# A change to a kernel

A Trainium2 kernel in Tile for eight cores. Each change is traced through the code before it is run; then its result is given, and at the end why.

## The inputs

From the reference program:

~~~python
D_MODEL = 1024
BATCH = 1
SEQ = 512
DEPTH = 1
CHUNK = 64
EPS = 1e-6
GMLP_BLOCK = 128
GMLP_GROUPS = 4
GMLP_GROUP_DIM = 128
GMLP_WIDTH = GMLP_GROUPS * GMLP_GROUP_DIM
HG_HEADS = 8
HG_DK = 128
HG_DV = D_MODEL // HG_HEADS
HG_WIDTH = HG_HEADS * HG_DK
HG_VWIDTH = HG_HEADS * HG_DV
N_BRANCH = 2
D_FF = 4 * D_MODEL
IN_SPLITS = (GMLP_WIDTH, GMLP_WIDTH, HG_WIDTH, HG_WIDTH, HG_VWIDTH, HG_VWIDTH, D_MODEL, D_MODEL)
IN_COLS = sum(IN_SPLITS)
DEPTH_2 = 2
N_A = DEPTH_2 // 2
N_B = DEPTH_2 - N_A
N_HEADS = 16
HEAD_DIM = D_MODEL // N_HEADS
CONV_W = 3
D_FF_2 = 2816
Q_BLOCK = 128
_drawn_inputs = setup_float32
def setup_float32(seed=0):
    out = dict(first_inputs(seed))
    for name, value in second_inputs(seed + 1).items():
        if name != "x":
            out[name + "_2"] = value
    return out
def setup_float32(seed=0):
    import zlib
    import numpy as np
    out = dict(_drawn_inputs(seed))
    spreads = {}
    factors = {'gmlp_ln_g': 3.265,
     'gmlp_ln_b': 8.0,
     'gmlp_bs': 2.757,
     'hg_norm_g': 2.942,
     'attn_norm_2': 3.383,
     'ffn_norm_2': 5.384,
     'kv_norm_2': 28.985,
     'k_norm_2': 31.997,
     'q_norm_2': 27.439}
    for name, (base, spread) in spreads.items():
        noise = np.random.default_rng([zlib.crc32(name.encode()), seed]).standard_normal(out[name].shape)
        drawn = base * np.exp(spread * noise) if base else spread * noise
        out[name] = __import__('jax').numpy.asarray(drawn.astype(out[name].dtype))
    for name, factor in factors.items():
        out[name] = (out[name] * factor).astype(out[name].dtype)
    return out
def setup_inputs():
    return {k: jnp.asarray(v).astype(jnp.bfloat16) for k, v in setup_float32(0).items()}
~~~

## The kernel

This version passes the check below. Parts that the changes do not touch are left out, as marked.

~~~python
import concourse.bass as bass
from concourse import mybir
F32 = mybir.dt.float32
F16 = mybir.dt.float16
BF = mybir.dt.bfloat16
ACT = mybir.ActivationFunctionType
OP = mybir.AluOpType
AX = mybir.AxisListType
RG = [list(range(8))]
ALL8 = ("core_a", "core_b", "hbm")
EPS = 1e-6
def input_shard_spec():
    return {
        "gmlp_ln_g": (None, ALL8),
        "gmlp_ln_b": (None, ALL8),
        "gmlp_ws": (None, ("core_a", "core_b"), None, None),
        "gmlp_bs": (None, ("core_a", "core_b"), None),
        "w_up_a": (None, None, ALL8),
        "w_up_b": (None, None, ALL8),
        "w_out": (None, None, ALL8),
        "norm_ffn": (None, ALL8),
        "w_ff1": (None, None, ALL8),
# ... lines 23 to 33 left out
SEGS = ((0, 256), (256, 256))
def kernel(tc, ins, outs):
    from contextlib import ExitStack
    with ExitStack() as es:
        Kern(tc, ins, outs[0], es).build()
def weave(lag, a, b):
    for _ in range(lag):
        next(a, None)
    live = [a, b]
# ... lines 43 to 49 left out
    def __init__(self, i, t0, W, prev):
        self.i, self.t0, self.W, self.prev = i, t0, W, prev
        self.NT, self.NC = W // 128, W // 32
        self.tiles = range(t0 // 128, (t0 + W) // 128)
class Kern:
    def __init__(self, tc, ins, out, es):
        self.tc, self.nc, self.ins, self.out, self.es = tc, tc.nc, ins, out, es
        self.uid = 0
        op = lambda n, **k: es.enter_context(tc.tile_pool(name=n, bufs=1, **k))
        self.cp, self.wp, self.agp, self.rot = op("const"), op("weights"), op("ag"), op("rot")
        self.pp = op("ps", space=bass.MemoryType.PSUM)
    def id(self):
        self.uid += 1
        return self.uid
    def a(self, s, shape, dt, name):
        return self.ap_.tile(shape, dt, name="%s_%d" % (name, s.i))
    def r2(self, s, shape, dt, tag):
        return self.ap_.tile(shape, dt, name="%s_%d" % (tag, self.id()), tag=tag, bufs=len(SEGS))
    def xt(self, s):
        return self.rot.tile([128, s.W], F32, name="xres_%d" % self.id(), tag="xres", bufs=5)
    def r(self, shape, dt, tag="t"):
        n = 1
        for d in shape[1:]:
            n *= d
        by = n * mybir.dt.size(dt)
        cls, bufs = ("w2k", 8) if by > 1024 else ("w1k", 24) if by > 512 else ("w5h", 8) if by > 64 else ("tiny", 24)
        return self.rot.tile(shape, dt, name="%s_%d" % (tag, self.id()), tag=cls, bufs=bufs)
    def ps(self, shape, dt=F32):
        return self.pp.tile(list(shape), dt, name="ps_%d" % self.id(), tag="ps", bufs=7)
    def warm(self, n):
        for _ in range(n):
            self.mm(self.wps[:], self.idb[:], self.wrow[:], True, True)
    def mm(self, out, lhsT, rhs, start, stop):
        return self.nc.tensor.matmul(out, lhsT, rhs, start=start, stop=stop)
    def kmm(self, out, wfn, rfn, n):
        for j in range(n):
            self.mm(out, wfn(j), rfn(j), j == 0, j == n - 1)
    def act(self, out, in_, f, **kw):
        return self.nc.scalar.activation(out, in_, f, **kw)
    def tt(self, out, a, b, op, eng=None):
        return (eng or self.nc.vector).tensor_tensor(out, a, b, op)
    def stt(self, out, in0, s, in1, op0, op1):
        return self.nc.vector.scalar_tensor_tensor(out, in0, s, in1, op0, op1)
    def ts(self, out, in0, s1, op0, s2=None, op1=OP.bypass, eng=None):
        return (eng or self.nc.vector).tensor_scalar(out, in0, s1, s2, op0, op1)
    def agt(self, shape, dt, tag):
        pool = self.ap_ if tag in ("fin", "agm") else self.agp
        return pool.tile(shape, dt, name="%s_%d" % (tag, self.id()), tag=tag, bufs={"ag": 5, "fin": 4, "agm": 1}.get(tag, 2))
    def gather(self, s, srcs, stream):
        outs = [self.agt([src.shape[0], 8] + list(src.shape[1:]), dt, tag) for src, dt, tag in srcs]
        with self.tc.collective(replica_groups=RG, shared_outs=[o[:] for o in outs], sems=len(srcs), stream="%s%d" % (stream, s.i)) as cc:
            incs = [cc.remote_dma_broadcast_einops(o[:], src, remote_sem=sem, repeat="R p f -> S p R f")
                    for o, (src, _, _), sem in zip(outs, srcs, cc.sems)]
            for o, inc, sem in zip(outs, incs, cc.sems):
                cc.wait_inc(sem, inc, acquire=[o[:]])
        return outs
    def a2a(self, s, src, F, dt, tag):
        o = self.agt([128, 8, F], dt, tag)
        with self.tc.collective(replica_groups=RG, shared_outs=[o[:]], sems=1, stream="m%d" % s.i) as cc:
            (recv,) = cc.sems
            inc = cc.remote_dma_broadcast_einops(o[:], src, remote_sem=recv, rearrange="R p S f -> S p R f")
            cc.wait_inc(recv, inc, acquire=[o[:]])
        return o
    def later(self, src, shape, name, parts=None):
        t = self.wp.tile(shape, BF, name=name)
        for dst, sr in (parts(t) if parts else [(t[:], src)]):
            self.pending.append((t, dst, sr))
        return t
    def pump(self, n=1):
        for t, dst, src in self.pending[:n]:
            self.nc.vector.memset(dst[0:1, 0:1] if len(dst.shape) == 2 else dst[0:1, 0:1, 0:1], 0.0)
            self.nc.sync.dma_start(dst, src, allow_slow_non_contiguous=dst.shape[-1] < 16)
        del self.pending[:n]
    def table(self, name):
        self.nc.scalar.preload_act_table_set(name)
    def load(self, src, shape, name, pool=None):
        t = (pool or self.wp).tile(shape, BF, name=name)
        self.nc.sync.dma_start(t[:], src)
        return t
    def consts(self):
        nc, cp = self.nc, self.cp
        self.idf = cp.tile([128, 128], F32, name="idf")
# ... lines 132 to 134 left out
        self.nhalf = cp.tile([128, 8], F32, name="nhalf")
        nc.gpsimd.memset(self.nhalf[:], -0.5)
        self.epsc = cp.tile([128, 1], F32, name="epsc")
        nc.vector.memset(self.epsc[:], EPS)
        self.idb = cp.tile([128, 128], BF, name="idb")
        nc.vector.tensor_copy(self.idb[:], self.idf[:])
        self.idh = cp.tile([128, 128], F16, name="idh")
        nc.vector.tensor_copy(self.idh[:], self.idf[:])
        self.wrow = cp.tile([128, 512], BF, name="wrow")
        nc.gpsimd.memset(self.wrow[:], 1.0)
        self.wps = self.pp.tile([128, 512], F32, name="wps", tag="warm", bufs=1)
        self.c32 = cp.tile([128, 128], F32, name="c32")
        nc.vector.memset(self.c32[:], 32.0)
        self.id32 = cp.tile([128, 128], F32, name="id32")
        self.ts(self.id32[:], self.idf[:], 32.0, OP.mult)
        self.onesb = cp.tile([128, 128], BF, name="onesb")
        nc.vector.memset(self.onesb[:], 1.0)
        self.onerow = cp.tile([128, 256], F32, name="onerow")
        nc.vector.memset(self.onerow[:], 1.0)
    def consts2(self):
        nc, cp = self.nc, self.cp
        self.tri = cp.tile([128, 32], F32, name="tri")
        nc.gpsimd.memset(self.tri[:], 1.0)
        for r in range(4):
            s = slice(32 * r, 32 * r + 32)
            nc.gpsimd.affine_select(out=self.tri[s, :], in_=self.tri[s, :], compare_op=OP.is_ge, fill=0.0, base=0,
                                    pattern=[[1, 32]], channel_multiplier=-1)
        self.cmask = cp.tile([128, 128], BF, name="cmask")
        nc.gpsimd.memset(self.cmask[:], 0.0)
        nc.gpsimd.affine_select(out=self.cmask[:], in_=self.cmask[:], compare_op=OP.is_ge, fill=-1e30, base=0,
                                pattern=[[-1, 128]], channel_multiplier=1)
        self.blk = cp.tile([128, 128], BF, name="blk")
        nc.vector.memset(self.blk[:], 0.0)
        nc.vector.memset(self.blk[0:64, 0:64], 1.0)
        nc.vector.memset(self.blk[64:128, 64:128], 1.0)
        self.sel = cp.tile([2, 2, 128], F32, name="sel")
        nc.gpsimd.tensor_copy(self.sel[:], self.idf[0:2, 0:2].unsqueeze(2).to_broadcast([2, 2, 128]))
    def loads(self):
        nc, ins = self.nc, self.ins
        b1 = self.ap_
        gm8 = self.cp.tile([8, 128], BF, name="gm8")
        nc.scalar.dma_start(gm8[:], ins["norm_mix"][0, :].rearrange("(j p) -> j p", p=128))
        self.x4 = []
        for t in range(4):
            self.x4.append(self.load(ins["x"][0, 128 * t:128 * t + 128, :], [128, 1024], "x4_%d" % t, b1))
        pid = self.pid = nc.sync.partition_id()
        wi = ins["w_in"]
        def win(base, n, name):
            return self.load(wi[0, :, bass.ds(pid * n + base, n)].rearrange("(j p) n -> p j n", p=128), [128, 8, n], name, b1)
        self.wzf = win(2048, 128, "wzf")
        self.wzq = win(1024, 128, "wzq")
        self.wzi = win(3072, 128, "wzi")
        self.wzv = win(512, 64, "wzv")
        self.wzu = win(0, 64, "wzu")
        self.wzo = win(4096, 128, "wzo")
        self.wga = win(5120, 128, "wga")
        self.wgb = win(6144, 128, "wgb")
        p = self.ps((128, 8), BF)
        nc.tensor.transpose(p[:], gm8[:], self.idb[0:8, 0:8])
        self.g_mix = self.cp.tile([128, 8], F32, name="g_mix")
        nc.vector.tensor_copy(self.g_mix[:], p[:])
        vr = self.vr = self.cp.tile([64, 128], BF, name="vrow")
        nc.vector.memset(vr[:], 0.0)
        d = lambda r, n, src, c0=0, c1=128: nc.sync.dma_start(vr[r:r + n, c0:c1], src)
        d(0, 1, ins["hg_norm_g"][0:1, :])
        d(1, 1, ins["norm_ffn"][0:1, :])
        d(2, 1, ins["final_norm"][:].unsqueeze(0))
        d(3, 1, ins["attn_norm_2"][0:1, bass.ds(pid * 128, 128)])
        d(4, 2, ins["ffn_norm_2"][:, :])
        d(6, 3, ins["a_conv_2"][0])
        for m in range(3):
            n = 128 if m < 2 else 96
            d(9 + 6 * m, 6, ins["ffn_conv_2"][:, :, 128 * m:128 * m + n].rearrange("l i c -> (l i) c"), 0, n)
        d(27, 1, ins["kv_norm_2"][bass.ds(pid * 128, 128)].unsqueeze(0))
        d(28, 1, ins["attn_norm_2"][1:2, bass.ds(pid * 128, 128)])
        d(43, 1, ins["b_f_2"][:].unsqueeze(0), 0, 2)
        d(46, 1, ins["gmlp_ln_g"][0:1, :], 0, 64)
        d(47, 1, ins["gmlp_ln_b"][0:1, :], 0, 64)
        for h in range(2):
            d(44, 1, ins["k_norm_2"][:].unsqueeze(0), 64 * h, 64 * h + 64)
            d(45, 1, ins["q_norm_2"][0:1, :], 64 * h, 64 * h + 64)
        self.bsrow = b1.tile([64, 128], BF, name="bsrow")
        nc.sync.dma_start(self.bsrow[:], ins["gmlp_bs"][0, 0:1, :].to_broadcast([64, 128]))
        ws = self.ws = self.load(ins["gmlp_ws"][0, 0], [128, 128], "ws", b1)
        self.xown = self.load(ins["x"][0, :, bass.ds(pid * 128, 128)].rearrange("(t p) c -> p t c", p=128), [128, 4, 128], "xown", b1)
        self.wupa = self.load(ins["w_up_a"][0].rearrange("(j p) n -> p j n", p=64), [64, 8, 128], "wupa")
        self.wupb = self.std("w_up_b", 1024, 128)
        self.wout = self.std("w_out", 1024, 128)
        self.wff1 = self.std("w_ff1", 1024, 512)
        self.pending = []
        w2 = ins["w_ff2"][0].rearrange("(j p) n -> p j n", p=128)
        self.wff2 = self.later(None, [128, 4, 1024], "wff2", lambda t: [(t[:, 0:2], w2[:, 0:2]), (t[:, 2:4], w2[:, 2:4])])
        ai = ins["a_w_in_2"]
        self.wain = [self.later(ai[0, :, bass.ds(pid * 128 + 1024 * i, 128)].rearrange("(j p) n -> p j n", p=128), [128, 8, 128], "wain%d" % i) for i in range(3)]
        self.waout = self.later(ins["a_w_out_2"][0].rearrange("(j p) n -> p j n", p=128), [128, 8, 128], "waout")
        self.wup, self.wdn = [], []
        self.ffw(0)
    def loads1(self):
        nc, b1, vr, ws = self.nc, self.ap_, self.vr, self.ws
        p = self.ps((128, 64), BF)
        nc.tensor.transpose(p[:], vr[:], self.idb[0:64, 0:64])
        vc = self.cp.tile([128, 64], F32, name="vcol")
        nc.vector.tensor_copy(vc[:], p[:])
        c = lambda i, n=128: vc[0:n, i:i + 1]
        self.g_hg, self.g_ffn, self.g_fin = c(0), c(1), c(2)
        self.g_f = [c(4), c(5)]
        self.cv_a = [c(6 + i) for i in range(3)]
        self.cv_f = [[[c(9 + 6 * m + 3 * l + i) for i in range(3)] for m in range(3)] for l in range(2)]
        self.g_kvo, self.g_q1o = c(27), c(28)
        self.bf_c, self.kn_c = c(43, 2), c(44)
        self.qn_c = self.cp.tile([128, 1], F32, name="qn_c")
        self.ts(self.qn_c[:], c(45), 0.125, OP.mult)
        self.g_ffn_h = self.cp.tile([128, 1], F32, name="g_ffn_h")
        self.ts(self.g_ffn_h[:], c(1), 0.5, OP.mult)
        self.g_ffn_h = self.g_ffn_h[:]
        self.gfa = self.cp.tile([128, 1], F32, name="gfa")
        self.tt(self.gfa[:], c(2), c(3), OP.mult)
        wtp = self.ps((128, 128), BF)
        nc.tensor.transpose(wtp[:], ws[:], self.idb[:])
        self.wsT = b1.tile([128, 128], BF, name="wsT")
        nc.vector.tensor_copy(self.wsT[:], wtp[:])
        nc.vector.memset(self.wsT[64:128, 0:64], 0.0)
        rsp = self.ps((64, 128))
        self.mm(rsp[:], self.onesb[:, 0:64], self.wsT[:], True, True)
        self.ln_g = c(46, 64)
        self.lnD = b1.tile([64, 128], F32, name="lnD")
        self.stt(self.lnD[:], rsp[:], c(47, 64), self.bsrow[:], OP.mult, OP.add)
    def std(self, n, K, cols, pool=None):
        return self.load(self.ins[n][0].rearrange("(j p) n -> p j n", p=128), [128, K // 128, cols], "w_" + n, pool)
    def ffw(self, l):
        nc, pid = self.nc, self.pid
        fu, fd = self.ins["ffn_w_up_2"], self.ins["ffn_w_down_2"]
        self.wup.append([self.later(fu[l, :, bass.ds(pid * 352 + 2816 * i, 352)].rearrange("(j p) n -> p j n", p=128), [128, 8, 352], "wup%d%d" % (l, i)) for i in range(2)])
        self.wdn.append(self.later(None, [128, 3, 1024], "wdn%d" % l, lambda t: [
            (t[:, 0:2, :], fd[l, 0:256, :].rearrange("(j p) n -> p j n", p=128)), (t[0:96, 2, :], fd[l, 256:352, :])]))
    def loads2(self):
        nc, ins, pid = self.nc, self.ins, self.pid
        kv, qg = ins["w_kvf_2"], ins["b_w_qg_2"]
        ld = lambda src, n, c: self.later(src[:, bass.ds(pid * 128 + c, 128)].rearrange("(j p) n -> p j n", p=128), [128, 8, 128], n)
        raw = {"k": ld(kv, "wk", 0), "v": ld(kv, "wv", 1024), "q": ld(qg[0], "wq", 0), "g": ld(qg[0], "wg", 1024)}
        raw["f"] = self.later(kv[:, bass.ds(pid * 2 + 2048, 2)].rearrange("(j p) n -> p j n", p=128), [128, 8, 2], "wf")
        self.wbout = self.later(ins["b_w_out_2"][0].rearrange("(j p) n -> p j n", p=128), [128, 8, 128], "wbout")
        self.ffw(1)
        self.fw = raw
    def rpow(self, ss, add, w):
        r = self.r([128, w], F32, "rs_r")
        t = self.r([128, w], F32, "rs_t")
        self.ts(t[:], ss, add, OP.add)
        self.nc.gpsimd.tensor_tensor(r[:], t[:], self.nhalf[:, 0:w], OP.pow)
        return r
    def diag(self, s, r4):
        dg = self.r([128, s.NT, 128], F32, "diag")
        self.tt(dg[:], self.idf[:].unsqueeze(1).to_broadcast([128, s.NT, 128]), r4.unsqueeze(2).to_broadcast([128, s.NT, 128]), OP.mult)
        return dg
    def spread(self, s, dg):
        p = self.ps((128, s.W))
        self.mm(p[:], self.c32[:], dg[:].rearrange("p a b -> p (a b)"), True, True)
        return p
    def rb1(self, s):
        s.r4 = self.rpow(self.sums(s)[:], 1024 * EPS, s.NT)
    def rb2(self, s):
        s.dg = self.diag(s, s.r4[:])
    def rb3(self, s):
        p = self.spread(s, s.dg)
        s.rb = self.r([128, s.W], F32, "rbc")
        self.act(s.rb[:], p[:], ACT.Copy)
    def scaled_x(self, s, *gs):
        s.xg = []
        for g in gs:
            xg = self.r([128, s.W], F32, "xg")
            self.act(xg[:], s.x[:], ACT.Copy, scale=g)
            s.xg.append(xg)
    def send(self, s, mm, half, g, more=()):
        p = mm(s)
        yield
# ... lines 310 to 336 left out
    def sends(self, A, B, warm1, warm2, warm3, *args, **kw):
        a, b = self.send(A, *args, **kw), self.send(B, *args, **kw)
        next(a)
        next(a)
        self.warm(warm1)
        next(b)
        next(a, None)
        next(b)
        self.warm(warm2)
        next(b, None)
        self.warm(warm3)
    def wmm(self, w, src):
        def mm(s):
            p, rhs = self.ps((128, s.W)), src(s)
            self.kmm(p[:], lambda j: w[:, j, :], lambda j: rhs[:, j, :], 8)
            return p
        return mm
    def sums(self, s):
        ss = self.r([128, s.ss.shape[2]], F32, "st_sum")
        self.nc.vector.tensor_reduce(ss[:], s.ss[:].rearrange("p r t -> p t r"), axis=AX.X, op=OP.add)
        return ss
    def rs(self, s):
        p = self.ps((128, s.W))
        self.kmm(p[:], lambda j: self.idh[:], lambda j: s.o[:, j, :], 8)
        return p
    def b1_in(self, s):
        nc = self.nc
        ss = self.r([128, s.NT], F32, "ss1")
        for k, t in enumerate(s.tiles):
            junk = self.r([128, 1024], BF, "junk")
            if k % 2 == 0:
                self.act(junk[:], self.x4[t][:], ACT.Square, accum_out=ss[:, k:k + 1])
            else:
                nc.vector.tensor_tensor_reduce(junk[:], self.x4[t][:], self.x4[t][:], 1.0, 0.0, OP.mult, OP.add, ss[:, k:k + 1])
        s.r1 = self.rpow(ss[:], 1024 * EPS, s.NT)
    def b1_dh(self, s):
        r1 = s.r1
        dh = s.dh = self.r([128, s.NT, 2, 128], BF, "dh")
        for k in range(s.NT):
            self.ts(dh[:, k, 0, :], self.id32[:], r1[:, k:k + 1], OP.mult)
            self.stt(dh[:, k, 1, :], self.id32[:], r1[:, k:k + 1], dh[:, k, 0, :], OP.mult, OP.subtract)
    def b1_hT(self, s):
        dh = s.dh
        hT = s.hT = self.a(s, [128, 8, s.W], F16, "hT")
        for j in range(8):
            p = self.ps((128, s.W))
            for k, t in enumerate(s.tiles):
                for q in range(2):
                    self.mm(p[:, 128 * k:128 * k + 128], self.x4[t][:, 128 * j:128 * j + 128], dh[:, k, q, :], q == 0, q == 1)
            if j % 2:
                self.act(hT[:, j, :], p[:], ACT.Copy, scale=self.g_mix[:, j:j + 1])
            else:
                self.ts(hT[:, j, :], p[:], self.g_mix[:, j:j + 1], OP.mult)
    def proj(self, s, w, m=128):
        o = self.ps((m, s.W))
        self.kmm(o[:], lambda j: w[:, j, :], lambda j: s.hT[:, j, :], 8)
        return o
    def tproj(self, s, w, n):
        o = self.ps((128, s.NT, n))
        for t in range(s.NT):
            for j in range(8):
                self.mm(o[:, t, :], s.hT[:, j, 128 * t:128 * t + 128], w[:, j, :], j == 0, j == 7)
        return o
    def b1_proj(self, s):
        nc, W, NT = self.nc, s.W, s.NT
        zf = self.proj(s, self.wzf)
        zfc = s.zfc = self.a(s, [128, W], F32, "zfc")
        self.ts(zfc[:], zf[:], -40.0, OP.max)
        L = self.softplus_neg(s, zfc[:], "Lf")
        zi = self.tproj(s, self.wzi, 128)
        C = s.C = self.a(s, [128, W], F32, "C")
        init = s.prev.C[:, s.prev.W - 1:s.prev.W] if s.prev else 0.0
        nc.vector.tensor_tensor_scan(C[:], self.onerow[:, 0:W], L[:], init, OP.mult, OP.add)
        C3 = s.C3 = self.v3(C)
        zl = self.r([128, W], F32, "zl")
        self.tt(zl[:], zfc[:], L[:], OP.add, nc.gpsimd)
        t1 = s.t1 = self.a(s, [128, W], F32, "hg1")
        self.tt(self.v3(t1), C3[:, :, 15:16].to_broadcast([128, s.NC, 32]), C3, OP.subtract)
        kx = self.r([128, W], F32, "kx")
        self.tt(kx[:], t1[:], zl[:], OP.add)
        kt0 = self.r([128, W], F32, "kt0")
        self.act(kt0[:], kx[:], ACT.Exp, scale=-1.0)
        v = s.v = self.a(s, [128, NT, 128], F32, "v")
        self.act(v[:], zi[:], ACT.Copy)
        kt = s.kt = self.a(s, [128, W], F32, "kt")
        self.ts(kt[:], kt0[:], 1e18, OP.min)
        NC = s.NC
        dm = self.r([128, NC], F32, "dm")
        if s.prev:
            self.tt(dm[:, 0:1], s.prev.C3[:, s.prev.NC - 1, 15:16], C3[:, 0, 15:16], OP.subtract)
        else:
            nc.vector.memset(dm[:, 0:1], 0.0)
        self.tt(dm[:, 1:NC], C3[:, 0:NC - 1, 15], C3[:, 1:NC, 15], OP.subtract)
        s.dd = self.a(s, [128, NC], F32, "dd")
        self.act(s.dd[:], dm[:], ACT.Exp)
    def v3(self, t):
        return t[:].rearrange("p (c s) -> p c s", s=32)
    def b1_zq(self, s):
        zq = self.proj(s, self.wzq)
        s.zqc = self.a(s, [128, s.W], F32, "zqc")
        self.ts(s.zqc[:], zq[:], -40.0, OP.max)
    def hg_q(self, s):
        W = s.W
        Lq = self.softplus_neg(s, s.zqc[:], "Lq")
        t1q = self.r([128, W], F32, "hg1q")
        self.tt(t1q[:], s.t1[:], Lq[:], OP.subtract)
        Eq = self.r([128, W], F32, "Eq")
        self.act(Eq[:], t1q[:], ACT.Exp)
        qt = s.qt = self.a(s, [128, W], F32, "qt")
        self.stt(qt[:], Eq[:], 1e18, s.zqc[:], OP.min, OP.mult)
        s.qh = self.a(s, [128, W], F32, "qh")
        self.tt(self.v3(s.qh), self.v3(qt), s.dd[:].unsqueeze(2).to_broadcast([128, s.NC, 32]), OP.mult)
    def b1_zvu(self, s):
        W, NT = s.W, s.NT
        z = self.ps((128, 512))
        s.zv, s.zu = z[:, 0:64 * NT].rearrange("p (t c) -> p t c", t=NT), z[0:64, 64 * NT:64 * NT + W]
        for t in range(NT):
            for j in range(8):
                self.mm(s.zv[:, t, :], s.hT[:, j, 128 * t:128 * t + 128], self.wzv[:, j, :], j == 0, j == 7)
        self.kmm(s.zu, lambda j: self.wzu[:, j, :], lambda j: s.hT[:, j, :], 8)
    def b1_gelu(self, s):
        self.act(self.gv[:, s.t0 // 128:s.t0 // 128 + s.NT, :], s.zv, ACT.Gelu)
        self.act(self.u[:, s.t0:s.t0 + s.W], s.zu, ACT.Gelu)
    def b1_ga(self, s):
        ga = self.proj(s, self.wga)
        s.tga = self.a(s, [128, s.W], F32, "tga")
        self.act(s.tga[:], ga[:], ACT.Tanh, scale=0.5)
    def b1_gb(self, s):
        gb = self.proj(s, self.wgb)
        s.tgb = self.a(s, [128, s.W], F32, "tgb")
        self.act(s.tgb[:], gb[:], ACT.Tanh, scale=0.5)
    def b1_zo(self, s):
        zo = self.proj(s, self.wzo)
        s.zoc = self.a(s, [128, s.W], F32, "zoc")
        self.ts(s.zoc[:], zo[:], -40.0, OP.max)
    def b1_x(self, s):
        p = self.ps((128, s.W), BF)
        for k, t in enumerate(s.tiles):
            self.nc.tensor.transpose(p[:, 128 * k:128 * k + 128], self.xown[:, t, :], self.idb[:])
        s.x = self.xt(s)
        self.act(s.x[:], p[:], ACT.Copy)
    def softplus_neg(self, s, z, name):
        e = self.r([128, s.W], F32, "spe")
        self.act(e[:], z, ACT.Exp, scale=-1.0)
        L = self.a(s, [128, s.W], F32, name)
        self.act(L[:], e[:], ACT.Ln, bias=1.0)
        return L
    def hg_core(self, s):
        nc, W, NT, NC = self.nc, s.W, s.NT, s.NC
        kt, v = s.kt, s.v
        kTp = self.ps((128, W))
        for t in range(NT):
            nc.tensor.transpose(kTp[:, 128 * t:128 * t + 128], kt[:, 128 * t:128 * t + 128], self.idf[:])
        kT = self.a(s, [128, W], F32, "kT")
        nc.vector.tensor_copy(kT[:], kTp[:])
        kvp = [self.ps((128, NT, 128)) for _ in range(4)]
        for t in range(NT):
            for r in range(4):
                q = slice(32 * r, 32 * r + 32)
                self.mm(kvp[r][:, t, :], kT[q, 128 * t:128 * t + 128], v[q, t, :], True, True)
        s.kvp = kvp
    def hg_score(self, s):
        nc, NT, NC, kt, qt = self.nc, s.NT, s.NC, s.kt, s.qt
        A = self.ps((128, NT, 32))
        for c in range(NC):
            t, r = c // 4, c % 4
            self.mm(A[32 * r:32 * r + 32, t, :], kt[:, 32 * c:32 * c + 32], qt[:, 32 * c:32 * c + 32], True, True)
        Abd = self.a(s, [128, NT, 128], F32, "Abd")
        nc.gpsimd.memset(Abd[:], 0.0)
        s.Abd = Abd
        for r in range(4):
            q = slice(32 * r, 32 * r + 32)
            self.tt(Abd[q, :, q], A[q, :, :], self.tri[q, :].unsqueeze(1).to_broadcast([32, NT, 32]), OP.mult)
    def hg_state(self, s):
        nc, NT, NC, dd, kvp = self.nc, s.NT, s.NC, s.dd, s.kvp
        T = s.T = self.a(s, [128, NC, 128], F32, "T")
        last = (lambda c: s.prev.T[:, s.prev.NC - 1, :] if c == 0 else T[:, c - 1, :])
        for c in range(NC):
            t, r = c // 4, c % 4
            if c == 0 and not s.prev:
                nc.vector.tensor_copy(T[:, 0, :], kvp[0][:, 0, :])
            else:
                self.stt(T[:, c, :], last(c), dd[:, c:c + 1], kvp[r][:, t, :], OP.mult, OP.add)
        s.last = last
    def hg_out(self, s):
        nc, W, NT, NC = self.nc, s.W, s.NT, s.NC
        v, Abd, last = s.v, s.Abd, s.last
        op_ = self.ps((128, W))
        for t in range(NT):
            self.mm(op_[:, 128 * t:128 * t + 128], v[:, t, :], Abd[:, t, :], True, False)
            for r in range(4):
                c = 4 * t + r
                if c or s.prev:
                    self.mm(op_[:, 32 * c:32 * c + 32], last(c), s.qh[:, 32 * c:32 * c + 32], False, r == 3)
        yield
        osq = self.r([128, W], BF, "sq")
        self.act(osq[:], op_[:], ACT.Square)
        og = self.r([128, W], F32, "ogx")
        self.stt(og[:], op_[:], self.g_hg, s.zoc[:], OP.mult, OP.mult)
        yield
        oss = self.ps((128, W))
        self.mm(oss[:], self.onesb[:], osq[:], True, True)
        lo = self.r([128, W], F32, "lo")
        self.act(lo[:], oss[:], ACT.Ln, scale=1.0 / 128, bias=self.epsc[:])
        ea = self.r([128, W], F32, "ea")
        self.stt(ea[:], lo[:], 0.5, s.Lo[:], OP.mult, OP.add)
        eb = self.r([128, W], F32, "eb")
        self.act(eb[:], ea[:], ACT.Exp, scale=-1.0)
        of = self.r([128, W], F16, "of")
        self.tt(of[:], og[:], eb[:], OP.mult)
        (s.oag,) = self.gather(s, [(of[:], F16, "ag")], "m")
    def gmlp(self):
        nc, gv = self.nc, self.gv
        st = self.r([128, 2, 4], F32, "lnst")
        nc.vector.tensor_reduce(st[:, 0, :], gv[:], axis=AX.X, op=OP.add)
        gsq = self.r([128, 4, 64], F32, "gsq")
        self.tt(gsq[:], gv[:], gv[:], OP.mult)
        nc.vector.tensor_reduce(st[:, 1, :], gsq[:], axis=AX.X, op=OP.add)
        (self.stg,) = self.gather(self.all, [(st[:].rearrange("p a b -> p (a b)"), F32, "stag")], "g")
    def gmlp2(self):
        nc, NT, gv = self.nc, 4, self.gv
        ln = self.r([128, 2 * NT], F32, "lnsum")
        nc.vector.tensor_reduce(ln[:], self.stg[:].rearrange("p r s -> p s r"), axis=AX.X, op=OP.add)
        mu = self.r([128, NT], F32, "mu")
        self.ts(mu[:], ln[:, 0:NT], 1.0 / 512, OP.mult)
        m2 = self.r([128, NT], F32, "m2")
        self.tt(m2[:], mu[:], mu[:], OP.mult)
        var = self.r([128, NT], F32, "var")
        self.stt(var[:], ln[:, NT:2 * NT], 1.0 / 512, m2[:], OP.mult, OP.subtract)
        self.mu, self.rl = mu, self.rpow(var[:], EPS, NT)
    def gmlp3(self):
        nc, NT, gv, mu, rl = self.nc, 4, self.gv, self.mu, self.rl
        nmr = self.r([128, NT], F32, "nmr")
        self.stt(nmr[:], mu[:], -1.0, rl[:], OP.mult, OP.mult)
        n1 = self.r([128, NT, 64], F16, "n1")
        for t in range(NT):
            self.act(n1[:, t, :], gv[:, t, :], ACT.Identity, scale=rl[:, t:t + 1], bias=nmr[:, t:t + 1])
        mx = self.ps((64, 512))
        for t in range(NT):
            self.mm(mx[:, 128 * t:128 * t + 128], n1[:, t, :], self.wsT[:], True, True)
        mb = self.r([64, 512], F32, "mb")
        self.stt(mb[:].rearrange("p (t q) -> p t q", t=NT), mx[:].rearrange("p (t q) -> p t q", t=NT), self.ln_g,
                 self.lnD[:].unsqueeze(1).to_broadcast([64, NT, 128]), OP.mult, OP.add)
        gm = self.r([64, 512], F16, "gm")
        self.tt(gm[:], mb[:], self.u[:], OP.mult)
        (self.gmag,) = self.gather(self.all, [(gm[:], F16, "agm")], "g")
    def b1_up(self, s):
        W = s.W
# ... lines 585 to 595 left out
    def evac(self, i, out, in_):
        if i % 2:
            self.act(out, in_, ACT.Copy)
        else:
            self.nc.vector.tensor_copy(out, in_)
    def ff1(self, s, ms):
        s.ffp = getattr(s, "ffp", [])
        for m in ms:
            p = self.ps((128, s.W))
            s.ffp.append(p)
            self.kmm(p[:], lambda j: self.wff1[:, j, 128 * m:128 * m + 128], lambda j: s.h[:, j, :], 8)
    def ff1_act(self, s):
        W = s.W
        s.ffa = a = self.a(s, [128, 4, W], F16, "ffact")
        for m in range(4):
            z = self.r([128, W], F32, "ffz")
            self.stt(z[:], s.ffp[m][:], 0.0, s.rb[:], OP.max, OP.mult)
            self.act(a[:, m, :], z[:], ACT.Square)
# ... lines 614 to 626 left out
    def ff2(self, s):
        W, a = s.W, s.ffa
        parts = self.r2(s, [128, 8, W], F16, "parts")
        for d in range(8):
            p = self.ps((128, W))
            self.kmm(p[:], lambda j: self.wff2[:, j, 128 * d:128 * d + 128], lambda j: a[:, j, :], 4)
            self.evac(d, parts[:, d, :], p[:])
        s.o = self.a2a(s, parts[:], s.W, F16, "ag")
    def l0_mm(self, s, i):
        p = self.ps((128, s.W))
        self.kmm(p[:], lambda j: self.wain[i][:, j, :], lambda j: s.h[:, j, :], 8)
        return p
    def l0_rr1(self, s):
        NT = s.NT
        s.sum2 = ss = self.sums(s)
        t = self.r([128, NT], F32, "l0t")
        self.stt(t[:], ss[:, 0:NT], EPS, ss[:, NT:2 * NT], OP.mult, OP.add)
        s.r2 = self.rpow(t[:], 1024 * EPS * EPS, NT)
    def l0_rr2(self, s):
        s.dg = self.diag(s, s.r2[:])
    def l0_rr3(self, s):
        p = self.spread(s, s.dg)
        s.rr2, s.rr = self.r([128, s.W], F32, "rr2"), self.r([128, s.W], F32, "rr")
        self.act(s.rr2[:], p[:], ACT.Square)
        self.act(s.rr[:], p[:], ACT.Copy)
    def l0_ch0(self, s, p1, p2):
        cs = self.r([128, s.W], F32, "cs")
        self.act(cs[:], p1[:], ACT.Copy)
        s.ch0 = self.r([128, s.W], F32, "ch0")
        self.tt(s.ch0[:], p2[:], cs[:], OP.mult)
    def l0_u(self, s, p0):
        W = s.W
# ... lines 659 to 668 left out
    def l0_x(self, s):
        r1 = self.rpow(s.sum2[:, 0:s.NT], 1024 * EPS, s.NT)
        r1b = self.spread(s, self.diag(s, r1[:]))
        x2 = self.xt(s)
        self.stt(x2[:], r1b[:], self.g_fin, s.x[:], OP.mult, OP.mult)
        s.x = x2
        self.scaled_x(s, self.g_f[0])
    def l0_pair(self, A, B):
        a1, a2 = self.l0_mm(A, 1), self.l0_mm(A, 2)
        self.l0_rr1(A)
        self.l0_rr2(A)
        self.l0_ch0(A, a1, a2)
        self.l0_rr3(A)
        a0 = self.l0_mm(A, 0)
        self.l0_rr1(B)
        b1 = self.l0_mm(B, 1)
        self.l0_u(A, a0)
        self.l0_rr2(B)
        self.l0_rr3(B)
        b2 = self.l0_mm(B, 2)
        self.l0_ch0(B, b1, b2)
        b0 = self.l0_mm(B, 0)
        self.l0_u(B, b0)
        self.l0_x(A)
        self.l0_x(B)
    def halo(self, s, dst, src):
        if s.prev:
            self.nc.vector.tensor_copy(dst, src)
        else:
            self.nc.vector.memset(dst, 0.0)
    def conv(self, s, src, taps, out, n):
        W = s.W
        t0 = self.r([128, W], F32, "cv0")
        self.act(t0[0:n, :], src[0:n, 2:2 + W], ACT.Copy, scale=taps[2][0:n, :])
        t1 = self.r([128, W], F32, "cv1")
        self.stt(t1[0:n, :], src[0:n, 1:1 + W], taps[1][0:n, :], t0[0:n, :], OP.mult, OP.add)
        self.stt(out, src[0:n, 0:W], taps[0][0:n, :], t1[0:n, :], OP.mult, OP.add)
    def up(self, s, l, i, m):
        n = self.FN[m]
        w = self.wup[l][i]
        p = self.ps((n, s.W))
        self.kmm(p[:], lambda j: w[:, j, 128 * m:128 * m + n], lambda j: s.h[:, j, :], 8)
        return p
    FN = (128, 128, 96)
    def ffn_conv(self, s, l, pa):
        W, rb = s.W, s.rb
# ... lines 715 to 728 left out
    def ffn_gate(self, s, l, pg):
        W, cv = s.W, s.cv
        s.g = g = self.a(s, [128, 3, W], F16, "ffg%d" % l)
        for m, n in enumerate(self.FN):
            self.tt(cv[m][0:n, :], cv[3 + m][0:n, :], s.rb[0:n, :], OP.mult)
            self.tt(g[0:n, m, :], pg[m][:], cv[m][0:n, :], OP.mult)
    def ffn_pair(self, A, B, l):
        a = [self.up(A, l, 0, 0), self.up(A, l, 0, 1)]
        self.rb1(A)
        self.rb2(A)
        self.rb3(A)
        a.append(self.up(A, l, 0, 2))
        self.rb1(B)
        b = [self.up(B, l, 0, 0)]
        self.ffn_conv(A, l, a)
        self.pump(2)
        self.rb2(B)
        self.rb3(B)
        b += [self.up(B, l, 0, 1), self.up(B, l, 0, 2)]
        ag = [self.up(A, l, 1, m) for m in range(3)]
        self.ffn_conv(B, l, b)
        self.ffn_gate(A, l, ag)
        bg = [self.up(B, l, 1, m) for m in range(3)]
        self.ffn_gate(B, l, bg)
    def down(self, s, l):
        W, g = s.W, s.g
# ... lines 755 to 763 left out
    def l1_tiles(self):
        A = self.ap_.tile
        self.nb = [A([128, 512], F32, name="nb%d" % h) for h in range(2)]
        self.kn = A([128, 512], F16, name="kn")
        self.vs = A([128, 4, 128], F16, name="vs")
    def l1_proj(self, s):
        nc, W, NT, h = self.nc, s.W, s.NT, s.h
        sl = slice(s.t0, s.t0 + W)
        def proj(nm, o):
            self.kmm(o, lambda j: self.fw[nm][:, j, :], lambda j: (s.hq if nm in "qg" else h)[:, j, :], 8)
        pf = self.ps((2, W))
# ... lines 775 to 807 left out
        init = s.prev.c[:, s.prev.W - 1:s.prev.W] if s.prev else 0.0
# ... lines 809 to 833 left out
    def l1_score(self, s):
        nc = self.nc
        s.P = []
        for k, i in enumerate(s.tiles):
            for hd in range(2):
                hs = slice(64 * hd, 64 * hd + 64)
                n = 128 * (i + 1)
                S = self.ps((128, n))
# ... lines 842 to 848 left out
                P = self.r([128, 512], F16, "sP")
# ... lines 850 to 852 left out
    def l1_att(self, s):
# ... lines 854 to 856 left out
        for u, (P, rsum) in enumerate(s.P):
# ... lines 858 to 866 left out
            PT = self.r([128, 512], F16, "sPT")
# ... lines 868 to 878 left out
    def down_last(self, s):
        nc, g, dn, NT = self.nc, s.g, self.wdn[1], s.NT
# ... lines 881 to 886 left out
        for t in range(NT):
            for hf in range(2):
                p = self.ps((128, 512))
                for m in range(3):
                    n = 128 if m < 2 else 96
                    self.mm(p[:], g[0:n, m, 128 * t:128 * t + 128], dn[0:n, m, 512 * hf:512 * hf + 512], m == 0, m == 2)
                self.evac(hf, parts[:, 4 * hf:4 * hf + 4, 128 * t:128 * t + 128], p[:].rearrange("p (d c) -> p d c", d=4))
        s.o = self.a2a(s, parts[:], s.W, F16, "ag")
    def finish(self, s):
        p = self.rs(s)
        o = self.r([128, s.W], BF, "fin")
        self.tt(o[:], p[:], s.xtok[:], OP.add)
        gs = self.gather(s, [(o[:, 128 * k:128 * k + 128], BF, "fin") for k in range(s.NT)], "m")
        for k, t in enumerate(s.tiles):
            (self.nc.sync if k % 2 == 0 else self.nc.scalar).dma_start(
                self.out[0, 128 * t:128 * t + 128, :], gs[k][:].rearrange("p r c -> p (r c)"))
    def build(self):
        segs = []
        for i, (t0, W) in enumerate(SEGS):
            segs.append(Seg(i, t0, W, segs[-1] if segs else None))
        def each(*fs):
            for f in fs:
                for s in segs:
                    f(s)
        with self.tc.manual_schedule():
            self.table("natural_log_exp_and_others")
            self.consts()
            with self.tc.tile_pool(name="b1", bufs=1, reuse_waits="tile") as self.ap_:
                self.loads()
                each(self.b1_in)
                each(self.b1_dh, self.b1_hT)
                self.consts2()
                self.gv = self.ap_.tile([128, 4, 64], F32, name="gv")
                self.u = self.ap_.tile([64, 512], F32, name="u")
                A, B = segs
                self.all = Seg(9, 0, 512, None)
                self.b1_proj(A)
                self.b1_zq(A)
                self.b1_proj(B)
                self.b1_zq(B)
                self.hg_core(A)
                self.hg_q(A)
                self.b1_zo(A)
                self.hg_core(B)
                self.hg_state(A)
                self.pump(2)
                self.hg_q(B)
                self.b1_zo(B)
                self.hg_score(A)
                self.hg_state(B)
                self.hg_score(B)
                for s in segs:
                    s.Lo = self.softplus_neg(s, s.zoc[:], "Lo")
                self.table("gelu_and_others")
                each(self.b1_zvu, self.b1_gelu)
                self.pump(2)
                self.gmlp()
                self.loads1()
                hA, hB = self.hg_out(A), self.hg_out(B)
                each(self.b1_ga)
                next(hA)
                self.b1_gb(A)
                next(hB)
                self.b1_gb(B)
                self.table("natural_log_exp_and_others")
                next(hA)
                next(hB)
                self.pump(2)
                self.gmlp2()
                next(hA, None)
                self.gmlp3()
                next(hB, None)
                self.pump(5)
                each(self.b1_x)
                for s in segs:
                    self.scaled_x(s, self.g_ffn)
                each(self.b1_up)
                self.warm(2)
                self.sends(A, B, 2, 2, 0, self.wmm(self.wout, lambda s: s.mag), True, [self.g_ffn_h])
            self.wp = self.es.enter_context(self.tc.tile_pool(name="w2", bufs=1, reuse_waits="tile"))
            self.ap_ = self.es.enter_context(self.tc.tile_pool(name="b2", bufs=1, reuse_waits="tile"))
            self.loads2()
            self.l1_tiles()
            self.pump(5)
            self.ff_pair(A, B)
            for s in segs:
                self.scaled_x(s, self.gfa[:])
            each(self.ff2)
            self.warm(2)
            self.sends(A, B, 2, 3, 0, self.rs, False, [self.gfa[:]], more=[self.g_fin])
            self.l0_pair(A, B)
            self.pump(1)
            self.table("silu_and_others")
            self.warm(2)
            self.sends(A, B, 2, 3, 0, self.wmm(self.waout, lambda s: s.uag), False, [self.g_f[0]])
            self.ffn_pair(A, B, 0)
            for s in segs:
                self.scaled_x(s, self.g_kvo, self.g_q1o)
            each(lambda s: self.down(s, 0))
            self.table("natural_log_exp_and_others")
            self.warm(2)
            self.sends(A, B, 2, 3, 0, self.rs, False, [self.g_kvo, self.g_q1o])
            self.pump(9)
            weave(2, self.l1_proj(A), self.l1_proj(B))
            for s in segs:
                self.scaled_x(s, self.g_f[1])
            each(self.l1_score, self.l1_att)
            self.table("silu_and_others")
            self.warm(2)
            self.sends(A, B, 2, 3, 0, self.wmm(self.wbout, lambda s: s.oag), False, [self.g_f[1]])
            self.ffn_pair(A, B, 1)
            each(self.down_last)
            self.warm(2)
            each(self.finish)
~~~

## The check

Each version is built for the chip and then run in the instruction-level simulator with its race detector on. The run must end, and the outputs must be finite and agree with the reference within bounds. A version can fail by a data race, a semaphore race, a deadlock, NaN or inf, wrong values, a read of memory that it has not written, or a refusal by the build. The simulator fills memory that was never written with NaN and refuses most reads of bytes that still belong to an earlier tile. Tile gives a tile its slot at its first write; tiles of one tag take their slots in the order in which the code first writes them, while other ready work may be reordered; a deadlock over slots is found when the kernel is built.

## Change 1, to the kernel above

~~~diff
--- before.py
+++ after.py
@@ -375,10 +375,12 @@
         for k in range(s.NT):
             self.ts(dh[:, k, 0, :], self.id32[:], r1[:, k:k + 1], OP.mult)
             self.stt(dh[:, k, 1, :], self.id32[:], r1[:, k:k + 1], dh[:, k, 0, :], OP.mult, OP.subtract)
-    def b1_hT(self, s):
+    def b1_hT(self, s, js):
         dh = s.dh
-        hT = s.hT = self.a(s, [128, 8, s.W], F16, "hT")
-        for j in range(8):
+        if js[0] == 0:
+            s.hT = self.a(s, [128, 8, s.W], F16, "hT")
+        hT = s.hT
+        for j in js:
             p = self.ps((128, s.W))
             for k, t in enumerate(s.tiles):
                 for q in range(2):
@@ -397,53 +399,62 @@
             for j in range(8):
                 self.mm(o[:, t, :], s.hT[:, j, 128 * t:128 * t + 128], w[:, j, :], j == 0, j == 7)
         return o
-    def b1_proj(self, s):
-        nc, W, NT = self.nc, s.W, s.NT
-        zf = self.proj(s, self.wzf)
-        zfc = s.zfc = self.a(s, [128, W], F32, "zfc")
-        self.ts(zfc[:], zf[:], -40.0, OP.max)
-        L = self.softplus_neg(s, zfc[:], "Lf")
-        zi = self.tproj(s, self.wzi, 128)
-        C = s.C = self.a(s, [128, W], F32, "C")
+    def zf_mm(self, s):
+        s.zf = self.proj(s, self.wzf)
+    def zf_ev(self, s):
+        s.zfc = self.a(s, [128, s.W], F32, "zfc")
+        self.ts(s.zfc[:], s.zf[:], -40.0, OP.max)
+        s.L = self.softplus_neg(s, s.zfc[:], "Lf")
+    def zi_mm(self, s):
+        s.zi = self.tproj(s, self.wzi, 128)
+    def hg_C(self, s):
+        C = s.C = self.a(s, [128, s.W], F32, "C")
         init = s.prev.C[:, s.prev.W - 1:s.prev.W] if s.prev else 0.0
-        nc.vector.tensor_tensor_scan(C[:], self.onerow[:, 0:W], L[:], init, OP.mult, OP.add)
-        C3 = s.C3 = self.v3(C)
-        zl = self.r([128, W], F32, "zl")
-        self.tt(zl[:], zfc[:], L[:], OP.add, nc.gpsimd)
+        self.nc.vector.tensor_tensor_scan(C[:], self.onerow[:, 0:s.W], s.L[:], init, OP.mult, OP.add)
+        s.C3 = self.v3(C)
+        s.zl = self.r([128, s.W], F32, "zl")
+        self.tt(s.zl[:], s.zfc[:], s.L[:], OP.add, self.nc.gpsimd)
+    def hg_t(self, s):
+        W, C3 = s.W, s.C3
         t1 = s.t1 = self.a(s, [128, W], F32, "hg1")
         self.tt(self.v3(t1), C3[:, :, 15:16].to_broadcast([128, s.NC, 32]), C3, OP.subtract)
         kx = self.r([128, W], F32, "kx")
-        self.tt(kx[:], t1[:], zl[:], OP.add)
-        kt0 = self.r([128, W], F32, "kt0")
-        self.act(kt0[:], kx[:], ACT.Exp, scale=-1.0)
-        v = s.v = self.a(s, [128, NT, 128], F32, "v")
-        self.act(v[:], zi[:], ACT.Copy)
-        kt = s.kt = self.a(s, [128, W], F32, "kt")
-        self.ts(kt[:], kt0[:], 1e18, OP.min)
-        NC = s.NC
+        self.tt(kx[:], t1[:], s.zl[:], OP.add)
+        s.kt0 = self.r([128, W], F32, "kt0")
+        self.act(s.kt0[:], kx[:], ACT.Exp, scale=-1.0)
+        s.v = self.a(s, [128, s.NT, 128], F32, "v")
+        self.act(s.v[:], s.zi[:], ACT.Copy)
+    def hg_k(self, s):
+        s.kt = self.a(s, [128, s.W], F32, "kt")
+        self.ts(s.kt[:], s.kt0[:], 1e18, OP.min)
+    def hg_d(self, s):
+        NC, C3 = s.NC, s.C3
         dm = self.r([128, NC], F32, "dm")
         if s.prev:
             self.tt(dm[:, 0:1], s.prev.C3[:, s.prev.NC - 1, 15:16], C3[:, 0, 15:16], OP.subtract)
         else:
-            nc.vector.memset(dm[:, 0:1], 0.0)
+            self.nc.vector.memset(dm[:, 0:1], 0.0)
         self.tt(dm[:, 1:NC], C3[:, 0:NC - 1, 15], C3[:, 1:NC, 15], OP.subtract)
         s.dd = self.a(s, [128, NC], F32, "dd")
         self.act(s.dd[:], dm[:], ACT.Exp)
     def v3(self, t):
         return t[:].rearrange("p (c s) -> p c s", s=32)
-    def b1_zq(self, s):
-        zq = self.proj(s, self.wzq)
+    def zq_mm(self, s):
+        s.zq = self.proj(s, self.wzq)
+    def zq_ev(self, s):
         s.zqc = self.a(s, [128, s.W], F32, "zqc")
-        self.ts(s.zqc[:], zq[:], -40.0, OP.max)
-    def hg_q(self, s):
+        self.ts(s.zqc[:], s.zq[:], -40.0, OP.max)
+    def hg_q1(self, s):
         W = s.W
         Lq = self.softplus_neg(s, s.zqc[:], "Lq")
         t1q = self.r([128, W], F32, "hg1q")
-        self.tt(t1q[:], s.t1[:], Lq[:], OP.subtract)
-        Eq = self.r([128, W], F32, "Eq")
-        self.act(Eq[:], t1q[:], ACT.Exp)
+        self.tt(t1q[:], s.t1[:], Lq[:], OP.subtract, self.nc.gpsimd)
+        s.Eq = self.r([128, W], F32, "Eq")
+        self.act(s.Eq[:], t1q[:], ACT.Exp)
+    def hg_q2(self, s):
+        W = s.W
         qt = s.qt = self.a(s, [128, W], F32, "qt")
-        self.stt(qt[:], Eq[:], 1e18, s.zqc[:], OP.min, OP.mult)
+        self.stt(qt[:], s.Eq[:], 1e18, s.zqc[:], OP.min, OP.mult)
         s.qh = self.a(s, [128, W], F32, "qh")
         self.tt(self.v3(s.qh), self.v3(qt), s.dd[:].unsqueeze(2).to_broadcast([128, s.NC, 32]), OP.mult)
     def b1_zvu(self, s):
@@ -465,10 +476,11 @@
         gb = self.proj(s, self.wgb)
         s.tgb = self.a(s, [128, s.W], F32, "tgb")
         self.act(s.tgb[:], gb[:], ACT.Tanh, scale=0.5)
-    def b1_zo(self, s):
-        zo = self.proj(s, self.wzo)
+    def zo_mm(self, s):
+        s.zo = self.proj(s, self.wzo)
+    def zo_ev(self, s):
         s.zoc = self.a(s, [128, s.W], F32, "zoc")
-        self.ts(s.zoc[:], zo[:], -40.0, OP.max)
+        self.ts(s.zoc[:], s.zo[:], -40.0, OP.max)
     def b1_x(self, s):
         p = self.ps((128, s.W), BF)
         for k, t in enumerate(s.tiles):
@@ -481,20 +493,20 @@
         L = self.a(s, [128, s.W], F32, name)
         self.act(L[:], e[:], ACT.Ln, bias=1.0)
         return L
-    def hg_core(self, s):
-        nc, W, NT, NC = self.nc, s.W, s.NT, s.NC
-        kt, v = s.kt, s.v
+    def hg_kT(self, s):
+        nc, W, kt = self.nc, s.W, s.kt
         kTp = self.ps((128, W))
-        for t in range(NT):
+        for t in range(s.NT):
             nc.tensor.transpose(kTp[:, 128 * t:128 * t + 128], kt[:, 128 * t:128 * t + 128], self.idf[:])
-        kT = self.a(s, [128, W], F32, "kT")
-        nc.vector.tensor_copy(kT[:], kTp[:])
-        kvp = [self.ps((128, NT, 128)) for _ in range(4)]
+        s.kT = self.a(s, [128, W], F32, "kT")
+        self.act(s.kT[:], kTp[:], ACT.Copy)
+    def hg_kv(self, s):
+        NT, kT, v = s.NT, s.kT, s.v
+        s.kvp = [self.ps((128, NT, 128)) for _ in range(4)]
         for t in range(NT):
             for r in range(4):
                 q = slice(32 * r, 32 * r + 32)
-                self.mm(kvp[r][:, t, :], kT[q, 128 * t:128 * t + 128], v[q, t, :], True, True)
-        s.kvp = kvp
+                self.mm(s.kvp[r][:, t, :], kT[q, 128 * t:128 * t + 128], v[q, t, :], True, True)
     def hg_score(self, s):
         nc, NT, NC, kt, qt = self.nc, s.NT, s.NC, s.kt, s.qt
         A = self.ps((128, NT, 32))
@@ -502,7 +514,7 @@
             t, r = c // 4, c % 4
             self.mm(A[32 * r:32 * r + 32, t, :], kt[:, 32 * c:32 * c + 32], qt[:, 32 * c:32 * c + 32], True, True)
         Abd = self.a(s, [128, NT, 128], F32, "Abd")
-        nc.gpsimd.memset(Abd[:], 0.0)
+        nc.vector.memset(Abd[:], 0.0)
         s.Abd = Abd
         for r in range(4):
             q = slice(32 * r, 32 * r + 32)
@@ -548,9 +560,9 @@
     def gmlp(self):
         nc, gv = self.nc, self.gv
         st = self.r([128, 2, 4], F32, "lnst")
+        gsq = self.r([128, 4, 64], F32, "gsq")
+        self.act(gsq[:], gv[:], ACT.Square)
         nc.vector.tensor_reduce(st[:, 0, :], gv[:], axis=AX.X, op=OP.add)
-        gsq = self.r([128, 4, 64], F32, "gsq")
-        self.tt(gsq[:], gv[:], gv[:], OP.mult)
         nc.vector.tensor_reduce(st[:, 1, :], gsq[:], axis=AX.X, op=OP.add)
         (self.stg,) = self.gather(self.all, [(st[:].rearrange("p a b -> p (a b)"), F32, "stag")], "g")
     def gmlp2(self):
@@ -914,55 +926,79 @@
             with self.tc.tile_pool(name="b1", bufs=1, reuse_waits="tile") as self.ap_:
                 self.loads()
                 each(self.b1_in)
-                each(self.b1_dh, self.b1_hT)
-                self.consts2()
+                each(self.b1_dh)
+                A, B = segs
+                self.all = Seg(9, 0, 512, None)
                 self.gv = self.ap_.tile([128, 4, 64], F32, name="gv")
                 self.u = self.ap_.tile([64, 512], F32, name="u")
-                A, B = segs
-                self.all = Seg(9, 0, 512, None)
-                self.b1_proj(A)
-                self.b1_zq(A)
-                self.b1_proj(B)
-                self.b1_zq(B)
-                self.hg_core(A)
-                self.hg_q(A)
-                self.b1_zo(A)
-                self.hg_core(B)
+                self.b1_hT(A, range(8))
+                self.b1_hT(B, range(4))
+                self.zf_mm(A)
+                self.b1_hT(B, range(4, 6))
+                self.zf_ev(A)
+                self.b1_hT(B, range(6, 8))
+                self.consts2()
+                self.zf_mm(B)
+                self.zi_mm(A)
+                self.hg_C(A)
+                self.zf_ev(B)
+                self.zq_mm(A)
+                self.hg_t(A)
+                self.hg_C(B)
+                self.hg_k(A)
+                self.zi_mm(B)
+                self.hg_kT(A)
+                self.hg_d(A)
+                self.zq_ev(A)
+                self.zq_mm(B)
+                self.hg_t(B)
+                self.zq_ev(B)
+                self.hg_kv(A)
+                self.hg_k(B)
+                self.hg_d(B)
+                self.hg_kT(B)
+                self.zo_mm(A)
+                self.zo_ev(A)
+                self.hg_q1(A)
+                self.zo_mm(B)
                 self.hg_state(A)
-                self.pump(2)
-                self.hg_q(B)
-                self.b1_zo(B)
+                self.hg_kv(B)
+                self.zo_ev(B)
+                self.hg_q2(A)
+                self.b1_zvu(A)
                 self.hg_score(A)
+                self.hg_q1(B)
                 self.hg_state(B)
+                self.b1_zvu(B)
+                self.table("gelu_and_others")
+                each(self.b1_gelu)
+                self.gmlp()
+                hA, hB = self.hg_out(A), self.hg_out(B)
+                self.hg_q2(B)
+                next(hA)
                 self.hg_score(B)
+                self.table("natural_log_exp_and_others")
+                next(hB)
                 for s in segs:
                     s.Lo = self.softplus_neg(s, s.zoc[:], "Lo")
-                self.table("gelu_and_others")
-                each(self.b1_zvu, self.b1_gelu)
-                self.pump(2)
-                self.gmlp()
                 self.loads1()
-                hA, hB = self.hg_out(A), self.hg_out(B)
-                each(self.b1_ga)
                 next(hA)
-                self.b1_gb(A)
+                next(hA, None)
                 next(hB)
-                self.b1_gb(B)
-                self.table("natural_log_exp_and_others")
-                next(hA)
-                next(hB)
-                self.pump(2)
+                next(hB, None)
                 self.gmlp2()
-                next(hA, None)
                 self.gmlp3()
-                next(hB, None)
-                self.pump(5)
+                self.table("silu_and_others")
+                each(self.b1_ga, self.b1_gb)
                 each(self.b1_x)
                 for s in segs:
                     self.scaled_x(s, self.g_ffn)
+                self.pump(2)
                 each(self.b1_up)
+                self.pump(7)
                 self.warm(2)
                 self.sends(A, B, 2, 2, 0, self.wmm(self.wout, lambda s: s.mag), True, [self.g_ffn_h])
+                self.pump(2)
             self.wp = self.es.enter_context(self.tc.tile_pool(name="w2", bufs=1, reuse_waits="tile"))
             self.ap_ = self.es.enter_context(self.tc.tile_pool(name="b2", bufs=1, reuse_waits="tile"))
             self.loads2()
@@ -976,7 +1012,6 @@
             self.sends(A, B, 2, 3, 0, self.rs, False, [self.gfa[:]], more=[self.g_fin])
             self.l0_pair(A, B)
             self.pump(1)
-            self.table("silu_and_others")
             self.warm(2)
             self.sends(A, B, 2, 3, 0, self.wmm(self.waout, lambda s: s.uag), False, [self.g_f[0]])
             self.ffn_pair(A, B, 0)
~~~

### Trace

1. The hunks, in order.
- `b1_hT` takes `js`. The `hT` tile is made only when `js[0] == 0`, and the PSUM tiles per `j` are unchanged.
- `b1_proj` splits into `zf_mm`, `zf_ev`, `zi_mm`, `hg_C`, `hg_t`, `hg_k` and `hg_d`. State moves to `s.zf`, `s.L`, `s.zi`, `s.zl` and `s.kt0`.
- `b1_zq` and `hg_q` split. The `t1q` subtraction moves to GpSimd.
- `b1_zo` splits into `zo_mm` and `zo_ev`.
- `hg_core` splits into `hg_kT` and `hg_kv`. The evacuation of `kTp` moves to ScalarE.
- The `Abd` memset moves from GpSimd to VectorE.
- In `gmlp`, `gsq` becomes a ScalarE Square.
- `build` is reordered: `loads1`, the tables, the tanh gates, the `hg_out` generators, the gathers and the pumps move.
- The later `silu_and_others` preload goes.

2. Does each `hT` exist and is it whole before use? `b1_hT(A, range(8))` makes A's. For B, `range(4)` has `js[0] == 0` and makes it. `range(4, 6)` and `range(6, 8)` have first elements 4 and 6, so they take `s.hT`. Columns j = 0..7 are all written before `zf_mm(B)`, and `zf_mm(A)` reads only A's tile. Both `dh` tiles are written by `each(self.b1_dh)`. Closed.

3. Does the tag `ps`, with 7 slots, hold through the new interleaving? Live tiles are counted in code order.
- `zf_mm(A)` leaves 1 live. Two `hT` tiles pass through, at most 3 live, and `zf_ev(A)` frees zfA.
- `zf_mm(B)` 1, `zi_mm(A)` 2, `zf_ev(B)` 1, `zq_mm(A)` 2, `hg_t(A)` frees ziA to 1.
- `zi_mm(B)` 2, `hg_kT(A)` 3 then 2, `zq_ev(A)` 1, `zq_mm(B)` 2, `hg_t(B)` 1, `zq_ev(B)` 0.
- `hg_kv(A)` 4, `hg_kT(B)` 5 then 4, `zo_mm(A)` 5, `zo_ev(A)` 4, `zo_mm(B)` 5, `hg_state(A)` frees four to 1.
- `hg_kv(B)` 5, `zo_ev(B)` 4, `b1_zvu(A)` 5, `hg_score(A)` 6 then 5, `hg_state(B)` 1, `b1_zvu(B)` 2, `b1_gelu` 0.

The peak is 6 of 7. Every tile that must go is released by code written before the next claim.

4. Is the count still good if slots are handed out strictly in turn? Number kvA as 1-4, kTpB 5, zoA 6, zoB 7, kvB 8-11, zA 12, scoreA 13, zB 14. Tiles 8-11 need 1-4 read, which `hg_state(A)` does first. Tile 14 needs zoB gone, which `zo_ev(B)` does. Then op_A is 15, scoreB 16, op_B 17, the three of `loads1` 18-20, oss 21 and 22. Tile 15 needs 8, freed by `hg_state(B)`; tile 19 needs 12, freed by `b1_gelu`; tile 22 needs 15, read in the second `next(hA)`. No cycle appears.

5. Does every moved read have a writer under that name?
- `hg_t(A)` reads `s.C3` and `s.zl` from `hg_C(A)`, and `s.zi` from `zi_mm(A)`.
- `hg_C(B)` reads `s.prev.C` and follows `hg_C(A)`.
- `hg_kT(A)` reads `kt` from `hg_k(A)`; `hg_k(B)` precedes `hg_kT(B)`.
- `hg_state(A)` reads `dd` from `hg_d(A)`. `hg_q1(A)` reads `zqc` from `zq_ev(A)` and `t1`. `hg_q2` reads `s.Eq` and `dd`. `hg_score` reads `qt`, after `hg_q2` for each segment.
- `tri` comes from `consts2`, called long before `hg_score(A)`.

All are in order.

6. Do the generators read state too early? `hg_out(A)` and `hg_out(B)` only create generators. The body starts at the first `next`, where `s.Abd`, `s.last` and `s.qh` are read. A has all of them. For B, `hg_q2(B)` and `hg_score(B)` come before `next(hB)`. The second stage reads `self.g_hg`, and `loads1` runs before that second `next(hA)`. The third reads `s.Lo`, made by `softplus_neg` just before. The third `next(hA, None)` runs to the gather. Closed.

7. Do `gmlp2` and `gmlp3` find their data? `stg` comes from `gmlp`. `wsT`, `ln_g` and `lnD` come from `loads1`, which is earlier. `gv` and `u` are filled by `each(self.b1_gelu)` before `gmlp`. `g_ffn` for `scaled_x` is also after `loads1`.

8. Can the gather order hang? Every core runs the same program. Stream `g9` still carries the statistics then `agm`; `m0` and `m1` carry one each here. Both `of` gathers now precede the `gm` gather, the same on all cores. Tag `ag` has 5 buffers and `stag` 2, so neither first use is a reuse. No cycle follows.

9. Are the new operands legal? `t1q` on GpSimd reads `s.t1` and `Lq`, both SBUF, and writes SBUF, so the Trainium skill's ban on GpSimd in PSUM is met. `act(s.kT[:], kTp[:], ACT.Copy)` reads fp32 PSUM into fp32 SBUF. The `Abd` memset covers all of a fp32 SBUF tile before the four block writes on the same engine, and Tile orders them.

10. Is there a bank hazard in `hg_kv`? Row tile `r` writes `kvp[r]`, four distinct tiles, each taking a bank. The Trainium skill says different row tiles must not share a bank at once; separate live tiles prevent it. The part of the `z` tile that is used ends at column 64·2 + 256 = 384 floats, 1536 bytes, inside one bank, with its three groups finishing in turn.

11. Can the `rot` classes deadlock? At W = 256 fp32, a tile is 1024 bytes, class `w1k` with 24 slots. Held ones are two `dh`, then `zl`, `kt0` and `Eq` per segment, well below 24. `gsq` is also 1024 bytes. `lnst` is 32 bytes, in `tiny`, so its creation before `gsq` does not tie their order.

12. Do the activation tables cause wrong functions? `Lo` and the `lo`/`eb` stages follow the reload of `natural_log_exp_and_others`; GELU follows its own. Tanh now runs after `silu_and_others`. Whether that set holds tanh is not stated. The skill says a back-end pass places a load before each activation that needs one. The printed code between there and the removed preload uses Copy and Square on ScalarE, while `send` and `ff_pair` are partly left out.

13. Are the weights pumped? Pending after `loads` is 2 + 3 + 1 + 2 + 2 = 10. New pumps before `loads2` are 2 + 7 + 2 = 11, so the list empties as before. `wff2`, first used in `ff2`, is loaded in time. The tiles come from the original `wp`, made before it is replaced.

14. Numerically, Square replaces a product in fp32, and the other arithmetic is unchanged. `b1_up` and `send` are partly left out; their visible inputs `tga`, `tgb`, `x`, `oag` and `gmag` are all made before `each(self.b1_up)`.

15. No fault was followed to a failure. The riskiest new access is the claim of four `kvp` slots for B while zoB is live, closed by `self.hg_state(A)` standing just before `self.hg_kv(B)`. The residual doubt is tanh under the silu set and the left-out lines. The forecast is a pass.

Verdict before the run: it passes the check (chance of passing: 87 in 100).

### Result

The version passed the check.

## Why change 1 passed

A near version deadlocked:

~~~text
concourse.bass_interp.DeadlockException: Deadlock detected!
Tile ps_62_580 (needed by I-581, InstMatmult from kernel.py::83) is waiting for a slot of tag 'ps' of pool 'ps' (bufs=7); all of that tag's slots are held by ps_43_461, ps_56_521, ps_57_539, ps_58_540, ps_59_541, ps_60_542, ps_61_555.
If the tiles on a line above must be live at the same time, raise bufs= for their tag or give some of them another tag.
Core 0, ins I-582, InstMatmult from kernel.py::83 deadlocked waiting for instruction I-581, InstMatmult from kernel.py::83 to start in instruction I-582
[cut]
~~~

From that version to this one:

~~~diff
--- before.py
+++ after.py
@@ -953,4 +953,5 @@
                 self.zq_mm(B)
                 self.hg_t(B)
+                self.zq_ev(B)
                 self.hg_kv(A)
                 self.hg_k(B)
@@ -963,11 +964,10 @@
                 self.hg_state(A)
                 self.hg_kv(B)
+                self.zo_ev(B)
                 self.hg_q2(A)
                 self.b1_zvu(A)
                 self.hg_score(A)
-                self.zq_ev(B)
                 self.hg_q1(B)
                 self.hg_state(B)
-                self.zo_ev(B)
                 self.b1_zvu(B)
                 self.table("gelu_and_others")
~~~

The rule, from the check's text and the message: a `ps` tile takes one of 7 slots at its first write, in code order, so what blocks a claim must be released by work that can run before it.

The tight spot is `hg_score(A)`. Here zqB is freed by `self.zq_ev(B)` before `hg_kv(A)`, and zoB by `self.zo_ev(B)` before `b1_zvu(A)`. At the score, four kvB tiles and one `z` tile are live, so the score is the sixth.

In the near version both evacuations came later: `zq_ev(B)` after `hg_score(A)`, `zo_ev(B)` after `hg_state(B)`. The message lists seven holders. Counting ids, `ps_43` is zqB, `ps_56` zoB, `ps_57` to `ps_60` kvB, `ps_61` the `z` of A; `ps_62` is the score tile. The reader of zqB stood behind the VectorE products that read the score tile, and kvB and zoB were released later still. `b1_gelu`, which frees `z`, follows `hg_q1(B)`, which needs `zqc`. That the engines kept this code order under `manual_schedule` is likely; the message names the slots, not these readers. Moving only one of the two lines was not run; it would give seven live tiles.

The trace in hindsight. The forecast was right. Step 3 decided it: its recount, 5 live after `b1_zvu(A)` and 6 at `hg_score(A)`, holds, and it places `zq_ev(B)` and `zo_ev(B)` where they free their tiles. Step 4 agrees with turn-by-turn slots. Step 15 names the claim of kvB, where 5 are live; the near version broke two claims later, after that of `z`, at the score. Steps 12 and 14 rested partly on left-out lines, and step 12 on a set whose contents it could not confirm. The pass settles those doubts for the simulator's values only, not for the chip.

To carry over. When matmuls are interleaved ahead of their evacuations, count the live tiles of the PSUM tag at each claim, and where all of its slots are held, check that the reader that frees one of the holders is not queued behind work needing the tile being claimed.
